# A change to a kernel

A Trainium2 kernel in raw Bass. Each change is traced through the code before it is run; then its result is given, and at the end why.

## The inputs

From the reference program:

~~~python
D_MODEL = 2048
BATCH = 1
SEQ = 512
DEPTH = 1
DEC_BATCH = 8
DEC_SEQ = 1
PAST_LEN = 4096
PAGE_SIZE = 128
EPS = 1e-6
NEG_INF = -1e30
MIX_WIDTH = D_MODEL
A_GROUPS = 4
A_DIM = 128
A_WIDTH = A_GROUPS * A_DIM
CHUNK = 128
B_HEADS = 16
B_KV_HEADS = 2
B_HEAD_DIM = 64
GQA = B_HEADS // B_KV_HEADS
B_WIDTH = B_HEADS * B_HEAD_DIM
B_KV_WIDTH = B_KV_HEADS * B_HEAD_DIM
WINDOW = 128
N_BUCKETS = 32
MAX_DISTANCE = 128
C_HEADS = 4
C_QK_DIM = 64
C_V_DIM = 128
C_QK_WIDTH = C_HEADS * C_QK_DIM
C_WIDTH = C_HEADS * C_V_DIM
MLSTM_CHUNK = 64
IN_SPLITS = (A_WIDTH, A_WIDTH, B_WIDTH, B_KV_WIDTH, B_KV_WIDTH,
             C_QK_WIDTH, C_QK_WIDTH, C_WIDTH, C_WIDTH, C_HEADS, C_HEADS)
IN_WIDTH = sum(IN_SPLITS)
IN_OFFSETS = tuple(int(o) for o in np.cumsum(IN_SPLITS)[:-1])
D_FF = 5632
CONV_W = 3
kernel_name = "hybrid_sgu_swa_mlstm_convffn_step"
~~~

The reference program's inputs, by name, type and shape:

~~~text
x_prompt: float32 [1, 512, 2048]
x_sample: float32 [8, 1, 2048]
cache_swa_k: float32 [1, 8, 128, 2, 64]
cache_swa_v: float32 [1, 8, 128, 2, 64]
state_mlstm_C: float32 [1, 8, 4, 64, 128]
state_mlstm_n: float32 [1, 8, 4, 64]
state_mlstm_m: float32 [1, 8, 4]
state_ffn_conv: float32 [1, 8, 2, 11264]
rel_bias: float32 [32, 16]
norm1: float32 [1, 2048]
w_in: float32 [1, 2048, 3848]
a_v_gain: float32 [1, 512]
a_spatial_w: float32 [1, 4, 128, 128]
a_spatial_b: float32 [1, 4, 128]
b_q_gain: float32 [1, 64]
b_k_gain: float32 [1, 64]
b_sinks: float32 [1, 16]
c_gate_bias: float32 [1, 8]
c_h_gain: float32 [1, 512]
w_out: float32 [1, 2048, 2048]
norm2: float32 [1, 2048]
w_up: float32 [1, 2048, 11264]
ffn_conv_w: float32 [1, 3, 11264]
ffn_conv_b: float32 [1, 11264]
w_down: float32 [1, 5632, 2048]
~~~

## The kernel

This version passes the check below. Parts that the changes do not touch are left out, as marked.

~~~python
from contextlib import ExitStack
import numpy as np
import concourse.bass as bass
from concourse import mybir
F32 = mybir.dt.float32
F32R = mybir.dt.float32r
ACT = mybir.ActivationFunctionType
ALU = mybir.AluOpType
AX_X = mybir.AxisListType.X
P = 128
D = 2048
KC = D // P
T = 512
S = 8
N = T + S
NH = N // 2
NB = T // P
EPS = 1e-6
NEG = -1e30
IN_W = 3848
FF = 5632
F2 = 2 * FF
FC = FF // P
GC = 4
# ... lines 25 to 31 stand in the diff
U_OUT = Z_N
U_FFN = U_OUT + KC
U_GRP = 2 * GC
U_ALL = U_FFN + NG * (U_GRP + GC)
U_LAST = U_ALL - U_GRP - 2 * GC
def bucket_of(dist):
    n = max(dist, 0)
    if n < NBUCKET // 2:
        return n
    large = NBUCKET // 2 + int(np.float32(np.log(np.float32(n) / np.float32(16))) / np.log(8.0) * 16)
    return min(large, NBUCKET - 1)
# ... lines 43 to 48 left out
def hybrid_layer(nc, io):
# ... lines 50 to 52 left out
    class Region:
        def __init__(self, start, size):
            self.start, self.end, self.at = start, start + size, start
        def again(self):
            return Region(self.start, self.end - self.start)
        def take(self, name, shape, dt=F32):
            size = int(np.prod(shape[1:])) * 4
            size = (size + 31) // 32 * 32
            assert self.at + size <= self.end, (name, self.at + size - self.end)
            t = nc.alloc_sbuf_tensor_at(name, shape, dt, offset=self.at)
            self.at += size
            return t
    ACTB = 2 * KC * N * 4
    XB = KC * N * 4
    keep = Region(base, limit - base - 2 * ACTB - XB)
    r_act = Region(keep.end, ACTB)
    r_z = Region(r_act.end, ACTB)
    r_x = Region(r_z.end, XB)
    ident = keep.take("ident", [P, P])
    ones = keep.take("ones", [P, P])
    pairones = keep.take("pairones", [P, P])
    causal = keep.take("causal", [P, P])
    vrow = keep.take("vrow", [48, P])
    vecs = keep.take("vecs", [P, 48])
# ... lines 77 to 79 left out
    r_rs2 = Region(keep.at, N * 4)
# ... lines 81 to 104 left out
    zT = z1.take("zT", [P, Z_N, N])
# ... lines 106 to 108 left out
    xT = r_x.take("xT", [P, KC, N])
    ctx.enter_context(nc.allow_non_contiguous_dma(reason="small states, a few hundred elements"))
    ps = ctx.enter_context(nc.psum_tensor("ps", [P, 8, 512], F32))
# ... lines 112 to 126 left out
    z_free = sem("z_free")
# ... lines 128 to 135 left out
    wg_ready, g_part, g_copied, g_mm = (sem(n) for n in ("wg_ready", "g_part", "g_copied", "g_mm"))
    spilled = sem("spilled")
# ... lines 138 to 146 left out
    def cols_of(w, col):
        return w[:, bass.ds(col, P)].rearrange("(c p) n -> p c n", p=P)
# ... lines 149 to 155 left out
    r_ssq = Region(keep.at, 2 * N * 4)
# ... lines 157 to 161 left out
    cX = r_x.again()
    gi = cX.take("gi", [4, 8, N])
    cH = Region(gi_start := r_x.start, 6 * N * 4)
# ... lines 165 to 175 left out
    emts = z1.take("emts", [P, 32])
    kws = z1.take("kws", [P, 2, S])
    ns = z1.take("ns", [P, 2 * S])
    nq = z1.take("nq", [P, 2, S])
    hs = z1.take("hs", [P, 3, 32])
    m0 = z1.take("m0", [4, S])
    gs = z1.take("gs", [4, 2, S])
    dsq = z1.take("dsq", [P, 18, S])
    dvar = z1.take("dvar", [P, 18, S])
    w00 = z1.take("w00", [P, 4])
# ... lines 186 to 206 stand in the diff
    s_s = bS.take("s_s", [P, 129])
    bias_s = bS.take("bias_s", [P, P])
    p_t = bS.take("p_t", [P, P])
    kv8 = bS.take("kv8", [8, 2, P])
    ktb = bS.take("ktb", [P, P])
    sinkbc = z1.take("sinkbc", [P, 16])
    mxn = z1.take("mxn", [P, 4, 2, 4])
    bsink = z1.take("bsink", [P, 1])
    mx8 = z1.take("mx8", [P, 4])
    ax = r_act.again().take("ax", [P, 2, 8, N], F32R)
    r_bx = Region(r_act.start + ACTB // 2, ACTB // 2)
# ... lines 218 to 232 left out
    par_rows = Region(fA.at, 2 * GC * P * 4).take("par_rows", [20, 2, GC * P])
# ... lines 234 to 238 left out
    TT = 11
    TROWS = (S + 2) * TT
    trow = fZ.take("trow", [TROWS, 2 * FC // TT, P])
    sems = {}
    def s(name):
        if name not in sems:
            sems[name] = sem(name)
        return sems[name]
    bias_in = [sem("bias_in0"), sem("bias_in1")]
    begins = sem("begins")
# ... lines 249 to 254 stand in the diff
    STEPS, AHEAD = 32, 3
    ROUNDS = STEPS + AHEAD + 4
    FREE_ROUNDS = (5, 8, 12, 18, 25)
    DENSE = [m for m in range(ROUNDS) if m not in FREE_ROUNDS]
    assert len(DENSE) == 2 * KC + 2
    dense_in = {m: d for d, m in enumerate(DENSE)}
    x_early = 11
    EARLY_STORES = 12
    DIAG = [0, 512, 896, 1152]
    SCORE_AT = [(5, 0), (6, 0), (7, 0), (6, 384)]
    USED_IN = 4 + 4 * Z_N
# ... lines 266 to 269 left out
        def __call__(self, ins):
            self.n += 1
            ins.then_inc(self.sem, 1)
            self.eng.wait_ge(self.sem, self.n)
    out_count = [0]
    def store(eng, dst, src):
        out_count[0] += 16
        eng.dma_start(dst, src).then_inc(out_done, 16)
    def begun(eng):
        eng.sem_inc(begins)
# ... lines 280 to 317 stand in the diff
            for k in range(4):
                pe.wait_ge(w_lo, q0 + (k + 1))
                if before is not None:
                    before(k)
                tile_mm(k, bank, whi, wlo)
        def tile_mm(k, bank, w_h, w_l, x_h=None, x_l=None, ready=None):
            x_h, x_l = x_h or act_hi, x_l or act_lo
            for kind, (w, x) in enumerate(((w_h, x_h), (w_h, x_l), (w_l, x_h))):
                if ready is not None:
                    ready(k, kind)
# ... lines 328 to 335 left out
        def turn_x(i):
            pe.wait_ge(x_in[i], 16)
            for cg_ in range(4):
# ... lines 339 to 341 left out
                for c in range(4):
                    t = nc.tensor.transpose(ps[:, idx % XB5, c * P:(c + 1) * P],
                                            xtok[:, i, (4 * cg_ + c) * P:(4 * cg_ + c + 1) * P], ident[:])
# ... lines 345 to 355 left out
        nc.tensor.transpose(ps[:, 7, 0:42], vrow[0:42, :], ident[0:42, 0:42]).then_inc(vec_tr, 1)
# ... lines 357 to 362 left out
        for c in range(KC):
            t = nc.tensor.transpose(ps[:, 5, c * S:(c + 1) * S], xtok[0:S, 4, c * P:(c + 1) * P], ident[0:S, 0:S])
# ... lines 365 to 370 left out
        pe.wait_ge(z_free, 1)
# ... lines 372 to 386 left out
        mm.then_inc(g_mm, 1)
# ... lines 388 to 395 left out
        pe.wait_ge(z_free, 2)
        unit_mm(4, 2, before=turn_norm)
        with pe.Fori(1, (SLICE0 + 1) // 2) as i:
            for u in range(2):
                pe.wait_ge(z_free, i * 2 + (u + 1))
                unit_mm(i * 8 + 4 * u, 2 * u)
        def keys_and_values(g):
            for i in range(2):
                h = 2 * (g - SLICE0) + i
                for j in range(NB):
                    nc.tensor.transpose(ps[:, 4 + i, j * P:(j + 1) * P], zT[:, Z_CV + h, j * P:(j + 1) * P], ident[:])
            for j in range(NB):
                t = nc.tensor.transpose(ps[:, 6, j * P:(j + 1) * P], zT[:, Z_CK + g - SLICE0, j * P:(j + 1) * P], ident[:])
            if g > SLICE0:
                for h in range(4):
                    t = nc.tensor.transpose(ps[0:S, 7, h * P:(h + 1) * P], zT[:, Z_CV + h, T:N], ident[:])
                return t
            pe.wait_ge(s("c_rows"), 1)
            for j in range(NB):
                nc.tensor.transpose(ps[:, 7, 4 * j:4 * j + 4], gi[:, 2, j * P:(j + 1) * P], ident[0:4, 0:4])
                nc.tensor.transpose(ps[:, 7, 16 + 4 * j:20 + 4 * j], gi[:, 5, j * P:(j + 1) * P], ident[0:4, 0:4])
# ... lines 417 to 424 left out
        def scores(h):
            r, t2 = 64 * (h % 2), h // 2
            nc.tensor.matmul(ps[:, 4, :], sel[:, h, :], gi[:, 6, 0:T], start=True, stop=True)
            for j in range(NB):
                b, at = SCORE_AT[j]
                mm = nc.tensor.matmul(ps[:, b, at:at + T - j * P], zT[r:r + 64, Z_CK + t2, j * P:(j + 1) * P],
                                      zT[r:r + 64, Z_CQ + t2, j * P:T], start=True, stop=True)
            return mm
        def outputs(h):
# ... lines 434 to 438 left out
            if h == 0:
                for hp in range(2):
                    mm = nc.tensor.transpose(ps[0:S, 7, hp * P:(hp + 1) * P], kws[:, hp, :], ident[:])
# ... lines 442 to 448 left out
        def outer(hp):
            pe.wait_ge(s("c_vm"), 2 * hp + 2)
            for q in range(2):
                for half in range(2):
                    mm = nc.tensor.matmul(ps[64 * q:64 * q + 64, 4 + half, :], k8[:, hp * P + 64 * q:hp * P + 64 * q + 64],
                                          vm[:, q, half * 512:half * 512 + 512], start=True, stop=True)
            return mm
        def memory_out():
            for h in range(4):
                r = 64 * (h % 2)
                for b in range(S):
                    nc.tensor.matmul(ps[:, 4 + h % 2, S * h + b:S * h + b + 1], cst[r:r + 64, 2 * b + h // 2, :],
                                     zT[r:r + 64, Z_CQ + h // 2, T + b:T + b + 1], start=True, stop=True)
                mm = nc.tensor.matmul(ps[:, 4 + h % 2, 64 + S * h:64 + S * (h + 1)], ones[r:r + 64, :],
                                      nq[r:r + 64, h // 2, :], start=True, stop=True)
            return mm
        def late(g):
            if g == 21:
                for b, squares in ((4, nsq), (5, nsqa)):
                    pe.wait_ge(s("row_sq"), b - 3)
                    for c in range(4):
                        mm = nc.tensor.matmul(ps[0:4, b, :], band[:, 3 - c:7 - c], squares[:, c, :],
                                              start=(c == 0), stop=(c == 3))
                pe.wait_ge(s("ws_in"), 16)
                for c in range(4):
                    mm = nc.tensor.transpose(ps[:, 6, c * P:(c + 1) * P], ws[:, c, :], ident[:])
                for j in range(NB):
                    mm = nc.tensor.transpose(ps[:, 7, j * P:(j + 1) * P], zT[:, Z_BV, j * P:(j + 1) * P], ident[:])
            if g in (22, 23):
# ... lines 478 to 493 stand in the diff
                mm = nc.tensor.matmul(ps[:, 7, 8 * S:18 * S], pairones[:], dsq[:, 8:18, :], start=True, stop=True)
            if g == 29:
                pe.wait_ge(s("a_wst"), 1)
                for c in range(4):
                    for j in range(NB):
                        mm = nc.tensor.matmul(ps[:, 4 + c, j * P:(j + 1) * P], vnt[:, j, c, :], wst[:, c, :],
                                              start=True, stop=True)
            return mm
        def slice_pe(g):
            if g > SLICE0:
# ... lines 504 to 510 left out
                mm = late(g)
            mm.then_inc(slice_mm, 1)
        def new_keys():
            pe.wait_ge(slice_read, Z_N - 1 - SLICE0)
            pe.wait_ge(z_free, Z_N + 1)
            nc.tensor.transpose(ps[:, 0, 0:P], zT[:, Z_BK, T - P:T], ident[:])
            nc.tensor.transpose(ps[0:S, 0, 128:256], zT[:, Z_BK, T:N], ident[:])
            nc.tensor.transpose(ps[0:S, 0, 256:384], zT[:, Z_BV, T:N], ident[:])
            for c in range(4):
                t = nc.tensor.transpose(ps[0:S, 1, c * P:(c + 1) * P], zT[:, Z_AV + c, T:N], ident[:])
            t.then_inc(s("b_t"), 1)
# ... lines 522 to 528 stand in the diff
        def dense(d):
            u, k = U_OUT + d // 4, d % 4
            late, tile, half = d >= 2 * KC, 2 * (d // 4) + k % 2, k // 2
            if half == 0:
                if tile == 0:
                    pe.wait_ge(s("b_kv"), 1)
                elif tile == 1:
                    pe.wait_ge(z_free, Z_N + 2)
                elif tile < KC + 2:
                    pe.wait_ge(s("o_half"), tile - 1)
                else:
                    pe.wait_ge(z_free, Z_N + 1 + tile - KC)
# ... lines 541 to 553 left out
        def sample(m):
            if m == 2:
                pe.wait_ge(slice_read, LAST_SLICE - SLICE0 + 1)
                pe.wait_ge(s("kc_in"), 16 * 4)
                for b in range(S):
                    t = nc.tensor.transpose(ps[:, 4 + b // 4, (b % 4) * P:(b % 4 + 1) * P], kc_[:, b, :], ident[:])
# ... lines 560 to 566 left out
            if m == 4:
                pe.wait_ge(s("b_s8_read"), 1)
                nc.tensor.transpose(ps[:, 7, 0:P], s_t[:], ident[:]).then_inc(s("b_s8t"), 1)
            if m == 6:
                pe.wait_ge(s("b_p8"), 1)
                nc.tensor.transpose(ps[:, 7, 0:P], s_s[:, 0:P], ident[:]).then_inc(s("b_p8t"), 1)
# ... lines 573 to 578 left out
        def qk(n):
# ... lines 580 to 582 left out
            for r in range(2):
                keys = zT[64 * r:64 * r + 64, Z_BK, 0:T] if u // 4 == r else kd[64 * r:64 * r + 64, :]
                mm = nc.tensor.matmul(ps[:, 4 + r, lo:256], zT[64 * r:64 * r + 64, Z_BQ + u, i * P:(i + 1) * P],
                                      keys[:, (i - 1) * P + lo:(i + 1) * P], start=True, stop=True)
            mm.then_inc(s("b_qk"), 1)
        def turn(n):
# ... lines 589 to 591 left out
            for r in range(2):
                for kb in range(0 if n % 4 else 1, 2):
                    t = nc.tensor.transpose(ps[:, 6, (2 * r + kb) * P:(2 * r + kb + 1) * P],
                                            sx[:, n % 4, r, kb * P:(kb + 1) * P], ident[:])
# ... lines 596 to 616 left out
        with pe.Fori(1, KC // 2) as j:
            for k in range(4):
                if k < 2:
                    pe.wait_ge(z_free, j * 2 + (Z_N + 1 + k))
                pe.wait_ge(w_lo, j * 4 + (4 * U_LATE + k + 1))
                half_tile(k, k // 2, bx)
        def up_mm(q0, bank, before=None):
            for k in range(4):
                pe.wait_ge(w_lo, q0 + (k + 1))
                if before is not None:
                    before(k)
                tile_mm(k, bank, whi, wlo, h2_hi, h2_lo)
        def down_mm(q0, d0, x_hi=g_hi, x_lo=g_lo):
            for k in range(4):
# ... lines 631 to 639 left out
                yield k
# ... lines 641 to 647 left out
        def turn_params(grp, d0):
# ... lines 649 to 652 left out
            for c in range(2 * GC):
                t = nc.tensor.transpose(ps[:, 6, 20 * c:20 * c + 20], par_rows[:, c // GC, (c % GC) * P:(c % GC + 1) * P],
                                        ident[0:20, 0:20])
            t.then_inc(s("par_turn"), 1)
        def up_units(q0, use0, j, before=None, params=None):
            for u in range(2):
                pe.wait_ge(z_free, use0 + (2 * j + u + 1))
                up_mm(q0 + 4 * u, 2 * u, before if u == 0 else None)
                if before is not None and u == 0:
                    sum_squares()
                if params is not None and u == (0 if before is None else 1):
# ... lines 664 to 680 left out
        def turn_tail():
            pe.wait_ge(z_free, U_FFN + 8 * NG + 2)
            for r in range(2 * FC // TT):
                tails = ztail[:, TT * r:TT * r + TT, :].rearrange("p t s -> p (t s)")
                t = nc.tensor.transpose(ps[0:TROWS, 2 + r // 4, (r % 4) * P:(r % 4 + 1) * P], tails, ident[:])
            t.then_inc(s("t_turn"), 1)
        def turn_y(dt):
# ... lines 688 to 690 left out
            for j in range(NB):
                t = nc.tensor.transpose(ps[:, dt % 2, j * P:(j + 1) * P], xT[:, dt, j * P:(j + 1) * P], ident[:])
            t.then_inc(s("y_turn"), 1)
            if dt % 4 == 3:
# ... lines 695 to 698 left out
                for c in range(4):
                    t = nc.tensor.transpose(ps[0:S, 2 + q % 2, c * P:(c + 1) * P], xT[:, 4 * q + c, T:N], ident[:])
# ... lines 701 to 720 left out
    def _(act):
        link = Chain(act, chain_a)
# ... lines 723 to 739 left out
        def square(i, n=P):
            nc.scalar.activation(xtok[0:n, i, :], xtok[0:n, i, :], ACT.Square, accum_out=small[0:n, i:i + 1]).then_inc(s("x_sq"), 1)
# ... lines 742 to 751 left out
        for i, c in enumerate(K_ORDER):
            nc.scalar.activation(act_hi[:, c, :], xT[:, c, :], ACT.Copy, scale=vecs[:, G1 + c:G1 + c + 1]).then_inc(h_hi, 1)
# ... lines 754 to 772 left out
        nc.scalar.activation(small[:, 16:21], small[:, 8:13], ACT.Sqrt).then_inc(var_a, 1)
# ... lines 774 to 789 left out
        def values(g):
            for i in range(2):
                nc.scalar.activation(vtok[:, :, 2 * (g - SLICE0) + i, 0:P], ps[:, 4 + i, :].rearrange("p (j n) -> p j n", j=NB),
                                     ACT.Copy).then_inc(s("c_v_read"), 1)
                yield
            if g > SLICE0:
                nc.scalar.activation(v8[:], ps[0:S, 7, :], ACT.Copy).then_inc(s("c_v_read"), 1)
        def decays(h):
# ... lines 798 to 805 left out
            yield
        def outputs(h):
            nc.scalar.activation(qab[:], ps[:, 6, :], ACT.Abs).then_inc(s("c_abs"), 1)
            yield
# ... lines 810 to 816 left out
        def after_heads():
            act.wait_ge(z_free, Z_AV + 4 + 2)
            link(nc.scalar.activation(zT[:, Z_AV:Z_AV + 4, :], zT[:, Z_AV:Z_AV + 4, :], ACT.Gelu))
            yield
            act.wait_ge(s("c_head"), 4)
            for q in range(2):
                act.dma_start(cst[64 * q:64 * q + 64, :, :],
                              io["state_mlstm_C"].rearrange("l b (k two) d e -> two d (l b k) e", two=2)[q])\
                    .then_inc(s("c_in"), 16)
            nc.scalar.activation(nsq[:], zT[:, Z_CV:Z_CV + 4, 0:T], ACT.Square).then_inc(s("row_sq"), 1)
            yield
            nc.scalar.activation(nsqa[:], zT[:, Z_AV:Z_AV + 4, 0:T], ACT.Square).then_inc(s("row_sq"), 1)
        def late(g):
            if g == 21:
                nc.scalar.activation(zT[:, Z_BV, 0:T], ps[:, 7, :], ACT.Copy).then_inc(s("b_vt"), 1)
                nc.scalar.activation(wst[:].rearrange("p g n -> p (g n)"), ps[:, 6, :], ACT.Copy).then_inc(s("a_wt_read"), 1)
# ... lines 833 to 841 stand in the diff
                abs8.then_inc(s("c_abs8"), 1)
                for q in range(2):
                    store(act, io["n_sample"].rearrange("l b (k two) d -> two d (l b k)", two=2)[q], ns[64 * q:64 * q + 64, :])
                    act.dma_start(io["C_sample"].rearrange("l b (k two) d e -> two d (l b k) e", two=2)[q],
                                  cst[64 * q:64 * q + 64, :, :]).then_inc(s("cst_out"), 16)
                act.dma_start(bbc[:], bass.AP(tensor=asb.tensor, offset=asb.offset, ap=[[0, P], [P, 4], [1, P]])).then_inc(s("a_in"), 16)
            if g in (27, 28):
                for i in range(2):
# ... lines 850 to 861 stand in the diff
                nc.scalar.activation(dsq[:, 0:4, :], zT[:, Z_CV:Z_CV + 4, T:N], ACT.Square)
                nc.scalar.activation(dsq[:, 4:18, :], zT[:, Z_AV:Z_AV + 14, T:N], ACT.Square).then_inc(s("dec_sq"), 1)
            if g == 28:
                gate_act(Z_AU)
        def gate_act(first):
            act.wait_ge(z_free, first + 2 + 2)
            nc.scalar.activation(zT[:, first:first + 2, :], zT[:, first:first + 2, :], ACT.Gelu).then_inc(s("a_gelu"), 1)
        def slice_act(g):
            act.wait_ge(slice_mm, g - SLICE0 + 1)
            if g < SLICE0 + 2:
                yield from values(g)
            elif g < SLICE0 + 10:
                h = (g - SLICE0 - 2) // 2
                yield from (outputs(h) if (g - SLICE0) % 2 else decays(h))
                if g == 20:
                    yield from after_heads()
            else:
                yield from late(g)
# ... lines 880 to 887 left out
        def out_hi(d):
            u, k = U_OUT + d // 4, d % 4
            q_hi(4 * u + k, k, u % 2, OUT_RAW + 64 * ((u - U_OUT) // 2 + 1))
        for g in range(SLICE0, LAST_SLICE):
            work = slice_act(g)
            next(work, None)
            for k in range(4):
                u = g + 2
                if u < U_OUT:
                    q_hi(4 * u + k, k, u % 2, 16 * (u // 2) + 16)
# ... lines 898 to 903 stand in the diff
        for c in range(4):
            act.wait_ge(s("c_mix"), c + 1)
            mix_hi(Z_CO + c, c, "c_hi")
        new_keys()
        gate_act(Z_AU + 2)
        for c in range(4):
            if c == 2:
                out_hi(4)
            act.wait_ge(s("a_mix"), c + 1)
            mix_hi(Z_AU + c, 4 + c, "a_hi")
# ... lines 914 to 929 left out
        def exps(n):
            lo = 0 if n % 4 else P
            act.wait_ge(s("b_sc"), n + 1)
            for r in range(2):
                e = nc.scalar.activation(sx[:, n % 4, r, lo:257], sx[:, n % 4, r, lo:257], ACT.Exp, scale=-1.0,
# ... lines 935 to 944 left out
        def late_hi(u):
# ... lines 946 to 949 left out
            nc.scalar.activation(bx[:, 0, u, :], zT[:, Z_BQ + u, :], ACT.Copy).then_inc(s("b_hi"), 1)
# ... lines 951 to 960 left out
        def residual(n, u, tile):
            act.wait_ge(z_free, n + (Z_N + 3))
            nc.scalar.activation(ssq[:, u, :], xT[:, tile, :].rearrange("p a n -> p (a n)"), ACT.Square).then_inc(s("o_sq"), 1)
# ... lines 964 to 980 left out
        def norm_root(n, j):
            act.wait_ge(s("o_mean"), 1)
            nc.scalar.activation(rs2[:], rs2[:], ACT.Sqrt).then_inc(s("o_root"), 1)
# ... lines 984 to 1002 left out
        def ffn_group_act(q1, pair0, n0, grp, with_down, ends=False):
# ... lines 1004 to 1008 left out
            due = {} if with_down or ends else {(1, 3): [(norm_root, 0)]}
# ... lines 1010 to 1017 left out
            for u in range(1, units + (0 if ends else 1)):
                for k in range(4):
# ... lines 1020 to 1022 left out
                    for step, j in due.get((u, k), []):
# ... lines 1024 to 1044 left out
    def _(dve):
        link = Chain(dve, chain_v)
        mult, add, sub, mx = ALU.mult, ALU.add, ALU.subtract, ALU.max
        tt, stt, ts = nc.vector.tensor_tensor, nc.vector.scalar_tensor_tensor, nc.vector.tensor_scalar
        dve.nop().then_inc(z_free, 2)
# ... lines 1050 to 1053 left out
        def square(i):
            link(nc.vector.tensor_tensor_reduce(out=xtok[:, i, :], in0=xtok[:, i, :], in1=xtok[:, i, :], scale=1.0,
                                                scalar=0.0, op0=mult, op1=add, accum_out=small[:, i:i + 1]))
        for idx in range(1, 16, 2):
# ... lines 1058 to 1061 left out
            if idx == 7:
                dve.wait_ge(vec_tr, 1)
                nc.vector.tensor_copy(vecs[:, 0:42], ps[:, 7, 0:42]).then_inc(vec_ev, 1)
# ... lines 1065 to 1071 left out
        tt(wgs[:, :, 0:S], wg_raw[:], vecs[:, G1:G1 + KC].rearrange("p (c a) -> p c a", a=1).broadcast_to([P, KC, S]), mult)\
# ... lines 1073 to 1075 left out
        for i, c in enumerate(K_ORDER):
            dve.wait_ge(h_hi, i + 1)
            stt(out=act_lo[:, c, :], in0=xT[:, c, :], scalar=vecs[:, G1 + c:G1 + c + 1], in1=act_hi[:, c, :].bitcast(F32),
# ... lines 1079 to 1082 left out
        nc.vector.tensor_scalar(small[:, 8:13], small[:, 0:5], 1.0 / D, EPS, mult, add).then_inc(var_v, 1)
        dve.wait_ge(var_a, 1)
        link(nc.vector.reciprocal(small[:, 24:29], small[:, 16:21]))
        dve.wait_ge(const_made, 1)
        for i in range(NB):
            ts(xjunk[:, i * P:(i + 1) * P], ident[:], small[:, 24 + i:25 + i], None, mult)
        ts(xjunk[0:S, 512:512 + S], ident[0:S, 0:S], small[0:S, 28:29], None, mult).then_inc(rs_diag, 1)
# ... lines 1090 to 1093 left out
        def read_pairs(first, last):
            with dve.Fori(first, last) as i:
                for u in range(2):
                    dve.wait_ge(w_used, i * 8 + (4 * u + 8))
                    tt(zT[:, bass.ds(i * 2 + u, 1), :].rearrange("p a (h n) -> p (a h) n", h=2), pair(2 * u),
                       halves(rs1[:]), mult).then_inc(z_free, 1)
# ... lines 1100 to 1103 left out
        dve.wait_ge(g_mm, 1)
# ... lines 1105 to 1108 left out
        link(ts(gf[rf, 0, :], gf[rf, 0, :], gbf[rf, :], None, add))
        stt(out=gf[rf, 1, :], in0=gf[rf, 0, :], scalar=-1.0, in1=gf[rf, 0, :], op0=mult, op1=mx).then_inc(s("c_fabs"), 1)
        link(ts(gi[:, 0, :], gi[:, 0, :], gbi[:], None, add))
# ... lines 1112 to 1116 left out
        link(nc.vector.tensor_tensor_scan(gf[rf, 1, 0:T], gf[rf, 0, 0:T], gf[rf, 3, 0:T], 0.0, mult, add))
# ... lines 1118 to 1122 left out
        link(tt(gi[:, 4, :], gi[:, 1, :], gi[:, 3, :], add))
# ... lines 1124 to 1131 left out
        def keys(t2):
# ... lines 1133 to 1140 left out
            if t2 == 1:
                dve.wait_ge(s("n_in"), 32)
                link(tt(kws[:], zT[:, Z_CK:Z_CK + 2, T:N], cs[:, :, 0:S], mult))
                n_kb = ns[:].rearrange("p (b k) -> p k b", k=2)
                link(tt(n_kb, n_kb, cs[:, :, S:2 * S], mult))
                link(tt(n_kb, n_kb, kws[:], add))
                link(tt(nq[:], zT[:, Z_CQ:Z_CQ + 2, T:N], n_kb, mult))
            dve.wait_ge(s("c_v_read"), (2, 5)[t2])
        def scores(h):
            if h == 0:
                dve.wait_ge(out_done, 32)
            tt(tmpm[:].rearrange("p (j n) -> p j n", j=NB), ps[:, 4, :].rearrange("p (j n) -> p j n", j=NB),
               causal[:].rearrange("p (j n) -> p j n", j=1).broadcast_to([P, NB, P]), add).then_inc(s("c_masked"), 1)
# ... lines 1154 to 1158 left out
        def outputs(h):
# ... lines 1160 to 1165 left out
            link(nc.vector.reciprocal(den[:], den[:]))
            tt(zT[:, Z_CV + h, 0:T], ps[:, 5, :], den[:], mult).then_inc(s("c_head"), 1)
        def late(g):
            if g == 21:
                for b in (4, 5):
                    o = ts(head_rows[:, b - 4, :], ps[0:4, b, :], 1.0 / P, EPS, mult, add)
                o.then_inc(s("row_var"), 1)
                dve.wait_ge(s("row_root"), 1)
                link(nc.vector.reciprocal(head_rows[:], head_rows[:]))
                dve.wait_ge(s("a_wt_read"), 1)
            if g in (22, 23):
                tile, gain = ((Z_CV, GCH), (Z_AV, GAV))[g - 22]
                for c in range(4):
                    stt(out=zT[:, tile + c, 0:T], in0=zT[:, tile + c, 0:T], scalar=vecs[:, gain + c:gain + c + 1],
                        in1=ps[:, 4 + c, :], op0=mult, op1=mult)
            if g in (24, 25):
                for half in range(2):
                    c_v = cst[:].rearrange("p (b k) e -> p k b e", k=2)[:, g - 24, 4 * half:4 * half + 4, :]
                    link(tt(c_v, c_v, ps[:, 4 + half, :].rearrange("p (b e) -> p b e", b=4), add))
            if g in (23, 24):
                for q in range(2):
                    h = 2 * (g - 23) + q
                    tt(vm[:, q, :].rearrange("p (b e) -> p b e", b=S),
                       v8[:, h * P:(h + 1) * P].rearrange("p (a e) -> p a e", a=1).broadcast_to([S, S, P]),
                       ident[0:S, 0:S].rearrange("p (b a) -> p b a", a=1).broadcast_to([S, S, P]), mult)\
                        .then_inc(s("c_vm"), 1)
            if g == 22:
                dve.wait_ge(s("c_in"), 32)
                for hp in range(2):
                    c_v = cst[:].rearrange("p (b k) e -> p k b e", k=2)[:, hp, :, :]
                    link(tt(c_v, c_v, cs[:, hp, S:2 * S].rearrange("p (b a) -> p b a", a=1).broadcast_to([P, S, P]), mult))
            if g == 26:
                dve.wait_ge(s("c_abs8"), 1)
                link(tt(hs[:, 1, :], hs[:, 0, :], emts[:], mx))
                link(nc.vector.reciprocal(hs[:, 2, :], hs[:, 1, :]))
                for q in range(2):
# ... lines 1202 to 1208 stand in the diff
                ts(dvar[:, 0:8, :], ps[:, 7, 0:8 * S].rearrange("p (c b) -> p c b", b=S), 1.0 / P, EPS, mult, add)
                ts(dvar[:, 8:18, :], ps[:, 7, 8 * S:18 * S].rearrange("p (c b) -> p c b", b=S), 1.0 / 64, EPS, mult, add)\
                    .then_inc(s("dec_var"), 1)
                dve.wait_ge(s("dec_root"), 1)
                link(nc.vector.reciprocal(dvar[:], dvar[:]))
                normed = [(Z_CV + c, 1, c, GCH + c) for c in range(4)] + [(Z_AV + c, 1, 4 + c, GAV + c) for c in range(4)]
                normed += [(Z_BK, 1, 8, GBK), (Z_BQ, 8, 10, GBQ)]
                for tile, n, at, gain in normed:
                    o = stt(out=zT[:, tile:tile + n, T:N], in0=zT[:, tile:tile + n, T:N], scalar=vecs[:, gain:gain + 1],
                            in1=dvar[:, at:at + n, :], op0=mult, op1=mult)
                link(o)
            if g == 28:
                dve.wait_ge(s("a_in"), 32)
                for c in range(4):
                    o = ts(asmp[:, c, :], zT[:, Z_AV + c, T:N], w00[:, c:c + 1], bbc[:, c, 0:1], mult, add)
            if g == 29:
                dve.wait_ge(s("a_gelu"), 2)
                tt(zT[:, Z_AU:Z_AU + 4, T:N], zT[:, Z_AU:Z_AU + 4, T:N], asmp[:], mult)
                for c in range(4):
                    link(tt(amix[:].rearrange("p (j n) -> p j n", j=NB), ps[:, 4 + c, :].rearrange("p (j n) -> p j n", j=NB),
                            bbc[:, c:c + 1, :].broadcast_to([P, NB, P]), add))
                    tt(zT[:, Z_AU + c, 0:T], zT[:, Z_AU + c, 0:T], amix[:], mult).then_inc(s("a_mix"), 1)
# ... lines 1231 to 1237 left out
                (outputs if (g - SLICE0) % 2 else scores)(h)
            else:
                late(g)
            dve.drain().then_inc(slice_read, 1)
            dve.wait_ge(slice_read, g - SLICE0 + 1)
        def mix_lo(tile, c, name):
            tt(ax[:, 1, c, :], zT[:, tile, :], ax[:, 0, c, :].bitcast(F32), sub).then_inc(s(name), 1)
        def low_of_c():
            for c in range(4):
                dve.wait_ge(s("c_hi"), c + 1)
# ... lines 1248 to 1255 stand in the diff
                low_of_c()
            slice_dve(u)
        for r in range(2):
            o = nc.vector.tensor_copy(kd[64 * r:64 * r + 64, :], zT[64 - 64 * r:128 - 64 * r, Z_BK, 0:T])
        o.then_inc(s("b_kd"), 1)
        link(nc.vector.memset(qb_[:], 0.0))
        for kv in range(2):
            for q in range(2):
                o = nc.vector.tensor_copy(
                    qb_[64 * kv:64 * kv + 64, :, :].rearrange("p b (u q) -> p q u b", q=2)[:, q, 4 * kv:4 * kv + 4, :],
                    zT[64 * q:64 * q + 64, Z_BQ + 4 * kv:Z_BQ + 4 * kv + 4, T:N])
# ... lines 1267 to 1269 left out
        def sample(m):
            if m == 4:
                link(ts(s_s[:, P:P + 1], bsink[:], -1.0, None, mult))
                dve.wait_ge(s("b_s8t"), 1)
                nc.vector.tensor_tensor_reduce(out=s_s[:, 0:P], in0=ps[:, 7, 0:P], in1=bias_s[:], scale=-0.125,
                                               scalar=s_s[:, P:P + 1], op0=add, op1=ALU.min, accum_out=mx8[:, 0:1])                    .then_inc(s("b_max8"), 1)
            if m == 5:
                dve.wait_ge(s("b_exp8"), 1)
                link(nc.vector.reciprocal(mx8[:, 3:4], mx8[:, 2:3]))
                ts(s_s[:, 0:P], s_s[:, 0:P], mx8[:, 3:4], None, mult).then_inc(s("b_p8"), 1)
            if m == 7:
                dve.wait_ge(s("b_o8"), 1)
                for kv in range(2):
                    for q in range(2):
                        o = nc.vector.tensor_copy(
                            zT[64 * q:64 * q + 64, Z_BQ + 4 * kv:Z_BQ + 4 * kv + 4, T:N],
                            ps[64 * kv:64 * kv + 64, 7, 0:P].rearrange("p (b u q) -> p q u b", q=2, u=8)[:, q, 4 * kv:4 * kv + 4, :])
                o.then_inc(s("b_o8_read"), 1)
        def score(n):
# ... lines 1289 to 1293 left out
            nc.vector.tensor_copy(sx[:, b, :, 256], sinkbc[:, 2 * u:2 * u + 2])
            dve.wait_ge(s("b_qk"), n + 1)
            for r in range(2):
                o = nc.vector.tensor_tensor_reduce(
                    out=sx[:, b, r, lo:256], in0=ps[:, 4 + r, lo:256], in1=bst[:, u % 2, r, lo:256], scale=-0.125,
                    scalar=sinkbc[:, 2 * u + r:2 * u + r + 1], op0=add, op1=ALU.min, accum_out=mxn[:, b, r, 0:1])
            o.then_inc(s("b_sc"), 1)
        def scale(n):
            b, lo = n % 4, 0 if n % 4 else P
            dve.wait_ge(s("b_exp"), n + 1)
            link(nc.vector.reciprocal(mxn[:, b, :, 3], mxn[:, b, :, 2]))
            for r in range(2):
                o = ts(sx[:, b, r, lo:256], sx[:, b, r, lo:256], mxn[:, b, r, 3:4], None, mult)
            o.then_inc(s("b_prob"), 1)
        def read_o(n):
            u, i = n // 4, n % 4
            dve.wait_ge(s("b_o"), n + 1)
            nc.vector.tensor_copy(zT[:, Z_BQ + u, i * P:(i + 1) * P], ps[:, 7, 0:P]).then_inc(s("b_of"), 1)
        def add_half(d):
# ... lines 1313 to 1319 left out
            tt(x, pair(2 * (tile % 2)), x, add).then_inc(s("o_half"), 1)
        def late_lo(u):
            dve.wait_ge(s("b_hi"), u + 1)
            tt(bx[:, 1, u, :], zT[:, Z_BQ + u, :], bx[:, 0, u, :].bitcast(F32), sub).then_inc(s("b_lo"), 1)
        for m in range(ROUNDS + 1):
# ... lines 1325 to 1333 left out
            d = dense_in.get(m - 1)
# ... lines 1335 to 1339 left out
        def residual(i, u):
# ... lines 1341 to 1343 left out
            nc.vector.tensor_copy(gain2[:, u:u + 1], vecs[:, bass.ds(n + G2, 1)])
            dve.wait_ge(w_used, i * 4 + (4 * U_LATE + 7 + u))
            x2 = xT[:, tile, :].rearrange("p a (h n) -> p (a h) n", h=2)
            tt(x2, pair(2 * u), x2, add).then_inc(z_free, 1)
            dve.wait_ge(z_free, n + (Z_N + 3))
            dve.wait_ge(s("o_sq"), n + 1)
            tt(ssum[:], ssum[:], ssq[:, u, :], add).then_inc(s("o_sum"), 1)
# ... lines 1351 to 1362 left out
        ts(halves(rs2[:]), pair(4), 1.0 / D, EPS, mult, add).then_inc(s("o_mean"), 1)
        dve.nop().then_inc(s("d_add"), 2)
        dve.wait_ge(s("o_root"), 1)
        link(nc.vector.reciprocal(rs2[:], rs2[:]))
        def ffn_group_dve(u0, n0, d0, base, tail, with_down, ends=False):
# ... lines 1368 to 1372 left out
            def read(n, half, unit, j):
                z, name, bank = ((zg, "f_zg", 0), (za, "f_za", 2))[half]
                dve.wait_ge(w_used, u0 * 4 + (4 * unit + 8))
# ... lines 1376 to 1378 left out
                nc.vector.tensor_copy(ztail[:, bass.ds(tail(half, j), 1), :].rearrange("p a n -> p (a n)"), z[:, T:])\
                    .then_inc(z_free, 1)
            def conv(n, half, j):
# ... lines 1382 to 1385 left out
                for tap, from_col in ((1, 1), (0, 0)):
                    stt(out=c_[:, T:N], in0=old[:, tap, :], scalar=par[:, 16 + tap:17 + tap], in1=c_[:, T:N],
                        op0=mult, op1=add)
                    ins = stt(out=c_[:, 0:T], in0=z[:, from_col:from_col + T], scalar=par[:, 16 + tap:17 + tap],
                              in1=c_[:, 0:T], op0=mult, op1=add)
# ... lines 1391 to 1406 left out
            def down(m, k):
# ... lines 1408 to 1410 left out
                tt(x2, pair(4 + 2 * (k % 2)), x2, add).then_inc(s("d_add"), 1)
# ... lines 1412 to 1438 left out
        for e in range(16):
            dve.wait_ge(w_used, 4 * (U_ALL - GC) + e + 5)
            x2 = halves(xT[:, e, :])
            tt(x2, pair(4 + 2 * (e % 2)), x2, add).then_inc(s("d_add"), 1)
# ... lines 1443 to 1446 left out
    def _(pool):
        link = Chain(pool, chain_p)
        link(nc.gpsimd.memset(ident[:], 0.0))
        link(nc.gpsimd.affine_select(out=ident[:], in_=ident[:], compare_op=ALU.not_equal, fill=1.0, base=0,
# ... lines 1451 to 1456 left out
        for rows in range(2):
            cols = ident[:].rearrange("p (q m) -> p q m", q=4)[:, :, 4 * rows:4 * rows + 4]
            to = gsel[:, 32 * rows:32 * rows + 4]
            link(nc.gpsimd.tensor_tensor(to, cols[:, 0], cols[:, 1], ALU.add))
            for q in (2, 3):
                link(nc.gpsimd.tensor_tensor(to, to, cols[:, q], ALU.add))
        pool.sem_inc(s("gsel_made"), 1)
        link(nc.gpsimd.memset(pairones[:], 0.0))
        for q in range(2):
            link(nc.gpsimd.memset(pairones[64 * q:64 * q + 64, 64 * q:64 * q + 64], 1.0))
        link(nc.gpsimd.memset(causal[:], 0.0))
        link(nc.gpsimd.affine_select(out=causal[:], in_=causal[:], compare_op=ALU.is_ge, fill=NEG, base=0,
                                     pattern=[[1, P]], channel_multiplier=-1))
        for h in range(4):
            link(nc.gpsimd.tensor_copy(sel[:, h, :], ident[0:4, h:h + 1].broadcast_to([4, P])))
# ... lines 1472 to 1478 left out
        split_pairs(0, Z_N // 2)
# ... lines 1480 to 1486 left out
        for k in range(4):
            split(U_OUT, k)
            if k == 0:
                pool.wait_ge(s("c_sig"), 1)
                pool.wait_ge(slice_read, 27 - SLICE0 + 1)
            nc.gpsimd.tensor_tensor(zT[:, Z_CO + k, :], zT[:, Z_CV + k, :], zT[:, Z_CO + k, :], ALU.mult)                .then_inc(s("c_mix"), 1)
        for c in range(4):
            pool.wait_ge(s("a_hi"), c + 1)
            nc.gpsimd.tensor_tensor(ax[:, 1, 4 + c, :], zT[:, Z_AU + c, :], ax[:, 0, 4 + c, :].bitcast(F32), ALU.subtract)                .then_inc(s("a_lo"), 1)
        for k in range(4):
            split(U_OUT + 1, k)
        split_pairs(Z_N // 2 + 1, U_ALL // 2)
    @block.sync
    def _(sp):
# ... lines 1501 to 1510 left out
        load_pair([cols_of(w_in, COL_C), cols_of(w_in, COL_C + P)], None)
# ... lines 1512 to 1516 left out
            sp.dma_start(ns[64 * q:64 * q + 64, :],
                          io["state_mlstm_n"].rearrange("l b (k two) d -> two d (l b k)", two=2)[q]).then_inc(s("n_in"), 16)
        sp.dma_start(io["ffn_conv_sample"][0, :, 0, :], io["state_ffn_conv"][0, :, 1, :]).then_inc(s("conv_moved"), 16)
        load_pair([cols_of(w_in, COL_C + 2 * P), cols_of(w_in, COL_C + 3 * P)], 4)
        sp.wait_ge(x_ev_a, 8)
        sp.wait_ge(x_ev_v, 9)
        sp.dma_start(spill, xT[:].rearrange("p c n -> p (c n)")).then_inc(spilled, 16)
        asw = io["a_spatial_w"]
        sp.dma_start(ws[:], asw.rearrange("l g t s -> t (l g) s")).then_inc(s("ws_in"), 16)
        sp.dma_start(w00[:], bass.AP(tensor=asw.tensor, offset=asw.offset, ap=[[0, P], [P * P, 4], [1, 1]])).then_inc(s("a_in"), 16)
# ... lines 1527 to 1534 stand in the diff
            sp.wait_ge(w_lo, split)
            for k in range(4):
                row = (4 + 4 * (k // 2) if late else (12, 0)[k // 2]) * P
                src = w_out[row:row + 4 * P, bass.ds(col + (k % 2) * P, P)].rearrange("(c p) n -> p c n", p=P)
                sp.dma_start(rawq(k, u), src).then_inc(raw_in[u], 16)
        for v in range(2):
            load_out(v, 2 * P * v, False, 4 * (U_OUT + v) - 4)
        def bias_tile(u):
            for a in range(P // BR):
                sp.dma_start(bst[BR * a:BR * a + BR, u % 2, :, :],
# ... lines 1545 to 1561 left out
        sp.wait_ge(s("rel_out"), 16)
# ... lines 1563 to 1582 left out
        def params_of(name, col):
            flat = {"state_ffn_conv": "l b j f -> (l b j) f", "ffn_conv_w": "l j f -> (l j) f", "ffn_conv_b": "l f -> l f"}
            return io[name].rearrange(flat[name]).rearrange("r (h f) -> r h f", h=2)[:, :, bass.ds(col, GC * P)]
        def load_group(grp, col, split, with_down):
            def up(j):
                return [cols_of(w_up, col + j * P), cols_of(w_up, col + (FF + j * P))]
# ... lines 1589 to 1594 left out
            for rows, name in (((0, 16), "state_ffn_conv"), ((16, 19), "ffn_conv_w"), ((19, 20), "ffn_conv_b")):
                sp.dma_start(par_rows[rows[0]:rows[1], :, :], params_of(name, col)).then_inc(s("par_in"), 16)
            if with_down:
                load_pair(up(0), split)
                load_pair([down_of(col - GC * P, m) for m in (0, 1)], split + 8, True)
                load_pair([down_of(col - GC * P, m) for m in (2, 3)], split + 16, True)
# ... lines 1601 to 1649 left out
~~~

## The check

Each version is built for the chip and then run in the instruction-level simulator with its race detector on. The run must end, and the outputs must be finite and agree with the reference within bounds. A version can fail by a data race, a semaphore race, a deadlock, NaN or inf, wrong values, a read of memory that it has not written, or a refusal by the build. The simulator fills memory that was never written with NaN and refuses most reads of bytes that still belong to an earlier tile. The race detector takes semaphore waits and drains, with what follows from them, as order. Queue order serves between TensorE's matmuls and transposes, except in the row-tile case below; on another engine it does not order a compute instruction's write after an earlier compute instruction's read, whatever the distance. It also counts as data races, when nothing orders them, two engines on one PSUM bank and 32-partition quadrant, reads included; two matmuls from different row tiles of one tiling mode into one bank and quadrant; and two Pool instructions in which different Q7 cores both read or both write the same 16 partitions, the cores being counted from each operand's start partition. A wait on an engine's compute instruction covers its earlier compute instructions. Most reads of SBUF or PSUM bytes last written under another tensor's name are refused, padding included.

## Change 1, to the kernel above

~~~diff
--- before.py
+++ after.py
@@ -25,7 +25,7 @@
 NG = FC // GC
 WINDOW = 128
 NBUCKET = 32
-Z_CQ, Z_CK, Z_CV, Z_CO, Z_AV, Z_BK, Z_BV, Z_BQ, Z_AU, Z_N = 0, 2, 4, 8, 12, 16, 17, 18, 26, 30
+Z_CQ, Z_CK, Z_CV, Z_AV, Z_BK, Z_BV, Z_BQ, Z_CO, Z_AU, Z_N = 0, 2, 4, 8, 12, 13, 14, 22, 26, 30
 COL_C, COL_AV, COL_BK, COL_BQ, COL_AU, COL_G = 2304, 512, 2048, 1024, 0, 3840
 SLICE0 = 11
 K_ORDER = [4 * c + k for k in range(4) for c in range(4)]
@@ -186,21 +186,23 @@
     asmp = z1.take("asmp", [P, 4, S])
     nX = r_x.again()
     nsq = nX.take("nsq", [P, 4, T])
-    nvar = nX.take("nvar", [P, 2, T])
     head_rows = nX.take("head_rows", [4, 2, T])
     cst = nX.take("cst", [P, 2 * S, P])
+    nX = Region(r_x.end - 8704, 8704)
     nsqa = Region(nX.at, 8192).take("nsqa", [P, 4, T])
     vnt = Region(nX.at, 8192).take("vnt", [P, NB, 4, P])
     vm = nX.take("vm", [8, 2, S * P])
     def tiles_of_z(first, count):
         return Region(r_z.start + first * N * 4, count * N * 4)
+    nsqb = [tiles_of_z(Z_AU + i, 1).take(f"nsqb{i}", [P, T]) for i in range(2)]
+    nvar = [tiles_of_z(Z_AU + 2 + i, 1).take(f"nvar{i}", [P, T]) for i in range(2)]
     vtb = zT[:, Z_BV, 0:T].rearrange("p (j n) -> p j n", j=NB)
     amix = tiles_of_z(1, 1).take("amix", [P, T])
     kd = tiles_of_z(0, 1).take("kd", [P, T])
     bst = tiles_of_z(4, 2).take("bst", [P, 2, 2, 256])
     pt = tiles_of_z(6, 2).take("pt", [P, 2, 512])
-    sx = tiles_of_z(8, 4).take("sx", [P, 4, 2, 257])
-    bS = tiles_of_z(12, 4)
+    sx = tiles_of_z(Z_CO, 4).take("sx", [P, 4, 2, 257])
+    bS = tiles_of_z(Z_AV, 4)
     kct = bS.take("kct", [P, S, P])
     qb_ = bS.take("qb_", [P, S, 16])
     s_t = bS.take("s_t", [P, P])
@@ -249,6 +251,7 @@
     slice_mm = sem("slice_mm")
     slice_read = sem("slice_read")
     XB5 = 5
+    NORM_QUARTER = 1
     OUT_RAW = 16 * (Z_N // 2)
     RAW_MORE = 48 * (KC // 2)
     U_LATE = U_OUT + KC // 2
@@ -280,38 +283,40 @@
     def heads_of(ap, q):
         return ap.rearrange("p (k q b) -> p q k b", q=2, b=S)[:, q]
     LAST_SLICE = 29
-    NORM_SLICES = {24: (0, 1), 25: (2, 3), 26: (4, 5), 27: (6,), 28: (7, 8)}
+    NORMS = 9
     def b_tile(k):
         return (Z_BQ + k - 1, GBQ) if k else (Z_BK, GBK)
-    def squares_act(act, g):
-        for k in NORM_SLICES.get(g, ()):
-            act.wait_ge(z_free, b_tile(k)[0] + 3)
-            if k >= 2:
-                act.wait_ge(s("norm_var"), k - 1)
-            nc.scalar.activation(nsq[:, k % 2, :], zT[:, b_tile(k)[0], 0:T], ACT.Square).then_inc(s("norm_sq"), 1)
-    def roots_act(act, g):
-        for k in NORM_SLICES.get(g, ()):
-            act.wait_ge(s("norm_var"), k + 1)
-            nc.scalar.activation(nvar[:, k % 2, :], nvar[:, k % 2, :], ACT.Sqrt).then_inc(s("norm_root"), 1)
-    def norms_pe(pe, g):
-        for k in NORM_SLICES[g]:
-            pe.wait_ge(s("norm_sq"), k + 1)
-            mm = nc.tensor.matmul(ps[:, 6 + k % 2, :], pairones[:], nsq[:, k % 2, :], start=True, stop=True)
-        return mm
-    def norms_dve(dve, g, link):
-        for k in NORM_SLICES.get(g, ()):
-            if k >= 2:
-                dve.wait_ge(s("norm_out"), k - 1)
-            nc.vector.tensor_scalar(nvar[:, k % 2, :], ps[:, 6 + k % 2, :], 1.0 / 64, EPS,
-                                    ALU.mult, ALU.add).then_inc(s("norm_var"), 1)
-        for k in NORM_SLICES.get(g, ()):
-            tile, gain = b_tile(k)
-            dve.wait_ge(s("norm_root"), k + 1)
-            link(nc.vector.reciprocal(nvar[:, k % 2, :], nvar[:, k % 2, :]))
-            nc.vector.scalar_tensor_tensor(out=zT[:, tile, 0:T], in0=zT[:, tile, 0:T], scalar=vecs[:, gain:gain + 1],
-                                           in1=nvar[:, k % 2, :], op0=ALU.mult, op1=ALU.mult)\
-                .then_inc(s("norm_out"), 1)
-            dve.wait_ge(s("norm_out"), k + 1)
+    norm_of = {b_tile(k)[0] + 2: k for k in range(NORMS)}
+    def square_act(act, k):
+        if k == 0:
+            act.wait_ge(s("rel_out"), 16)
+            act.wait_ge(g_mm, 1)
+        act.wait_ge(z_free, b_tile(k)[0] + 3)
+        if k >= 2:
+            act.wait_ge(s("norm_mm"), k - 1)
+        nc.scalar.activation(nsqb[k % 2][:], zT[:, b_tile(k)[0], 0:T], ACT.Square).then_inc(s("norm_sq"), 1)
+    def root_act(act, k):
+        act.wait_ge(s("norm_var"), k + 1)
+        nc.scalar.activation(nvar[k % 2][:], nvar[k % 2][:], ACT.Sqrt).then_inc(s("norm_root"), 1)
+    def norm_pe(pe, u):
+        k = norm_of[u]
+        pe.wait_ge(z_free, u + 2)
+        pe.wait_ge(s("norm_sq"), k + 1)
+        nc.tensor.matmul(ps[:, 2 * ((u + 1) % 2), :], pairones[:], nsqb[k % 2][:], start=True, stop=True)\
+            .then_inc(s("norm_mm"), 1)
+    def norm_dve(dve, u, link):
+        k = norm_of[u]
+        tile, gain = b_tile(k)
+        var = nvar[k % 2]
+        dve.wait_ge(s("norm_mm"), k + 1)
+        if k >= 2:
+            dve.wait_ge(s("norm_out"), k - 1)
+        nc.vector.tensor_scalar(var[:], ps[:, 2 * ((u + 1) % 2), :], 1.0 / 64, EPS, ALU.mult, ALU.add)\
+            .then_inc(s("norm_var"), 1)
+        dve.wait_ge(s("norm_root"), k + 1)
+        link(nc.vector.reciprocal(var[:], var[:]))
+        nc.vector.scalar_tensor_tensor(out=zT[:, tile, 0:T], in0=zT[:, tile, 0:T], scalar=vecs[:, gain:gain + 1],
+                                       in1=var[:], op0=ALU.mult, op1=ALU.mult).then_inc(s("norm_out"), 1)
     @block.tensor
     def _(pe):
         def unit_mm(q0, bank, before=None):
@@ -478,16 +483,14 @@
                 for c in range(4):
                     mm = nc.tensor.matmul(ps[:, 4 + c, :], sel[:, c, :], head_rows[:, g - 22, :], start=True, stop=True)
             if g in (24, 25):
-                outer(g - 24)
+                mm = outer(g - 24)
             if g == 26:
-                memory_out()
+                mm = memory_out()
             if g in (27, 28):
                 for i in range(2):
                     for j in range(NB):
-                        nc.tensor.transpose(ps[:, 4 + i, j * P:(j + 1) * P],
-                                            zT[:, Z_AV + 2 * (g - 27) + i, j * P:(j + 1) * P], ident[:])
-            if g in NORM_SLICES:
-                mm = norms_pe(pe, g)
+                        mm = nc.tensor.transpose(ps[:, 4 + i, j * P:(j + 1) * P],
+                                                 zT[:, Z_AV + 2 * (g - 27) + i, j * P:(j + 1) * P], ident[:])
             if g == 27:
                 pe.wait_ge(s("dec_sq"), 1)
                 nc.tensor.matmul(ps[:, 7, 0:8 * S], ones[:], dsq[:, 0:8, :], start=True, stop=True)
@@ -522,7 +525,9 @@
         slice_pe(SLICE0)
         for u in range(SLICE0 + 1, Z_N):
             pe.wait_ge(z_free, u + 1)
-            unit_mm(4 * u, 2 * (u % 2))
+            if u - 1 in norm_of:
+                pe.wait_ge(s("norm_var"), norm_of[u - 1] + 1)
+            unit_mm(4 * u, 2 * (u % 2), before=lambda k: norm_pe(pe, u) if k == NORM_QUARTER and u in norm_of else None)
             if u == Z_N - 1:
                 new_keys()
             slice_pe(u)
@@ -833,9 +838,6 @@
                 act.wait_ge(s("row_var"), 1)
                 nc.scalar.activation(head_rows[:], head_rows[:], ACT.Sqrt).then_inc(s("row_root"), 1)
                 yield
-            if g == 22:
-                nc.scalar.activation(zT[:, Z_CO:Z_CO + 4, :], zT[:, Z_CO:Z_CO + 4, :], ACT.Sigmoid).then_inc(s("c_sig"), 1)
-                yield
             if g == 26:
                 for q in range(2):
                     abs8 = nc.scalar.activation(heads_of(hs[:, 0, :], q), heads_of(ps[:, 4 + q, 64:96], q), ACT.Abs)
@@ -850,12 +852,13 @@
                     v = nc.scalar.activation(vnt[:, :, 2 * (g - 27) + i, :], ps[:, 4 + i, :].rearrange("p (j n) -> p j n", j=NB), ACT.Copy)
                 v.then_inc(s("a_vt_read"), 1)
                 yield
-            roots_act(act, g)
             if g == 27:
                 act.wait_ge(s("dec_var"), 1)
                 nc.scalar.activation(dvar[:], dvar[:], ACT.Sqrt).then_inc(s("dec_root"), 1)
+                yield
+                act.wait_ge(z_free, Z_CO + 4 + 2)
+                nc.scalar.activation(zT[:, Z_CO:Z_CO + 4, :], zT[:, Z_CO:Z_CO + 4, :], ACT.Sigmoid).then_inc(s("c_sig"), 1)
             yield
-            squares_act(act, g + 1)
             if g == 26:
                 act.wait_ge(s("c_num8_read"), 1)
                 act.wait_ge(z_free, Z_BQ + 8 + 2)
@@ -898,6 +901,10 @@
                 else:
                     out_hi(k)
                 next(work, None)
+                if k == 1 and g + 1 in norm_of:
+                    root_act(act, norm_of[g + 1])
+                if k == 2 and g + 2 in norm_of:
+                    square_act(act, norm_of[g + 2])
             for _ in work:
                 pass
         act.wait_ge(w_used, USED_IN)
@@ -1202,7 +1209,6 @@
                     o = tt(zT[:, Z_CV:Z_CV + 4, T:N].rearrange("p (k q) b -> p q k b", q=2)[:, q],
                            heads_of(ps[:, 4 + q, 0:32], q), heads_of(hs[:, 2, :], q), mult)
                 o.then_inc(s("c_num8_read"), 1)
-            norms_dve(dve, g, link)
             if g in (27, 28):
                 dve.wait_ge(s("a_vt_read"), g - 26)
             if g == 27:
@@ -1248,8 +1254,10 @@
                 mix_lo(Z_CO + c, c, "c_lo")
         slice_dve(SLICE0)
         for u in range(SLICE0 + 1, Z_N):
-            if u == Z_BQ + 6:
+            if u == Z_CO:
                 dve.wait_ge(s("rel_out"), 16)
+            if u in norm_of:
+                norm_dve(dve, u, link)
             dve.wait_ge(w_used, 4 * u + 8)
             tt(halves(zT[:, u, :]), pair(2 * (u % 2)), halves(rs1[:]), mult).then_inc(z_free, 1)
             if u == Z_N - 1:
@@ -1527,8 +1535,8 @@
         sp.wait_ge(s("rel_read"), 1)
         sp.dma_start(bias_rows, brow[:].rearrange("h (a w) -> h a w", a=1).broadcast_to([16, BR + 1, 384]))\
             .then_inc(s("rel_out"), 16)
-        for a, b, col, unit in ((2, 6, COL_C, Z_CQ), (6, 8, COL_AV, Z_AV), (8, 9, COL_BK, Z_BK),
-                                (9, 13, COL_BQ, Z_BQ), (13, 15, COL_AU, Z_AU)):
+        for a, b, col, unit in ((2, 4, COL_C, Z_CQ), (4, 6, COL_AV, Z_AV), (6, 7, COL_BK, Z_BK),
+                                (7, 11, COL_BQ, Z_BQ), (11, 13, COL_C + 8 * P, Z_CO), (13, 15, COL_AU, Z_AU)):
             with sp.Fori(a, b) as i:
                 load_pair([cols_of(w_in, i * (2 * P) + (col + (u - unit) * P)) for u in range(2)], i * 8 - 4)
         def load_out(u, col, late, split):
~~~

### Trace

1. The diff, hunk by hunk.
 - Tile map: CO moves from 8..11 to 22..25, AV to 8..11, BK to 12, BV to 13, BQ to 14..21. AU stays at 26..29.
 - r_x: `nvar` leaves, so `head_rows` and `cst` move down 4096 bytes. The second `nX` is pinned at `r_x.end - 8704`. `nsqb` goes to tiles 26/27, `nvar` to 28/29. `sx` follows Z_CO and `bS` follows Z_AV.
 - The norm helpers are rewritten. `norm_mm` is new, and the PSUM bank becomes `2 * ((u + 1) % 2)`.
 - PE `late` returns `mm` from each branch. The PE loop gains a `norm_var` wait and a `before` hook.
 - ACT: Sigmoid moves from slice 22 to 27. `root_act` sits at k == 1 and `square_act` at k == 2.
 - DVE: `norms_dve` becomes `norm_dve` before the unit read, and the `rel_out` wait moves to u == 22.
 - SP: the column ranges are reordered.

2. Weight columns, `i * 2P + col + (u - unit) * P`.
 - i=4 is AV: 1024+512-1024 = 512. i=6 is BK: 1536+2048-1536 = 2048, with BV at 2176. i=7 is BQ: 1792+1024-1792 = 1024.
 - i=11 is CO: 2816+(2304+1024)-2816 = 3328, which is COL_C plus 8 tiles, where CO lies after CQ, CK and CV. i=13 is AU: 0.
 - The ranges 2..15 have no gap.

3. Multi-tile spans.
 - `zT[:, Z_AV:Z_AV + 14, T:N]` covers 8..21: four AV, BK, BV and eight BQ, in the order that `dvar` indices 4..17 expect. Its wait `Z_BQ + 8 + 2` = 24 is reached when tile 21 is read (z_free = tile + 3).
 - Gelu waits for 14, which is tile 11. Sigmoid waits for 28, which is tile 25. Both match.

4. Space in r_x, 33280 bytes.
 - `nsq` is 0..8192, `head_rows` 8192..12288, `cst` 12288..20480. The pinned region starts at 24576, the offset where `nX.at` stood before, so `vm`, `nsqa` and `vnt` do not move.
 - Does `cst`, now lower, hit live `gi` (16640 bytes, row 6 at 12480)? The cst DMA follows `act.wait_ge(s("c_head"), 4)`, after the last head's scores and outputs. Stores from the earlier buffers are covered by `dve.wait_ge(out_done, 32)` in `scores(0)`.
 - `head_rows` is first written in slice 21, on four partitions. Placements of `v8` and `k8` are left out, so the use of 8192..12288 between slices 21 and 24 cannot be closed fully.

5. `norm_of` = {14:0, 16:1, 17:2, ..., 23:8}. PSUM at u=14:
 - Unit 14 accumulates in banks 0/1 and the norm matmul writes bank 2. Unit 13 used banks 2/3, and `pe.wait_ge(z_free, u + 2)` = 16 means that unit 13 is read.
 - DVE reads bank 2 before `norm_var`. Unit 15 enters bank 2 only after `norm_var` >= 1.
 - At u=17 (k=2) the bank is 0 and unit 18 waits for norm_var 3. At u=23 (k=8) the bank is 0 and unit 24 waits for 9.
 - The open accumulation groups are in other banks, so the matmul's clearing of written-bits touches none of them.

6. Does the chain of waits cycle? Take u=17, k=2.
 - ACT issues the square in iteration 15. It needs z_free 18 (tile 15 read) and norm_mm 1, from unit 14, already passed.
 - PE in unit 17, quarter 1, needs z_free 19 (tile 16 read) and norm_sq 3. Both are upstream.
 - DVE `norm_dve(17)` runs after `slice_dve(16)`. It waits for norm_mm 3, writes `norm_var`, then waits for the root.
 - ACT issues that root in iteration 16 at k == 1, after three `next(work)` calls. The weights of quarters 0 and 1 of unit 17 were issued in iteration 15.
 - u=16 (k=1): the square in iteration 14 needs tile 14, which DVE reads after `norm_dve(14)`. That needs the root from iteration 13. No cycle.

7. Could `slice_dve(u-1)` need an ACT part behind the root?
 - Slice 21: `row_root` comes in the first part, before any yield. Slice 22: ACT owes DVE nothing new.
 - Slice 20: DVE needs the `outputs` part. ACT's own `c_head` wait is met by `slice_dve(20)`, which needs no root of norm 21. The PE's `row_sq` waits sit in slice 21, after unit 21's norm.
 - Slices 13 to 20 pass through `decays` and `outputs`, whose bodies are partly left out. The printed lines show two segments in `outputs` and a trailing yield in `decays`. Three calls come before the root, and nothing printed needs a fourth.

8. Buffer reuse.
 - `nsqb[k % 2]` is rewritten after `norm_mm` >= k-1, so the matmul of k-2 is complete. `nvar[k % 2]` is rewritten after `norm_out` >= k-1, so the product of k-2 is complete. The reciprocal is linked and the root is waited for by `norm_root`.
 - Does unit 28 overwrite `nvar[0]` while the k=8 product still reads it? `slice_dve(23)` ends with `dve.drain().then_inc(slice_read, 1)` and a wait, which orders it.
 - Tile 26 after `nsqb[0]`: DVE waited for norm_mm 9 before reading unit 23.

9. First use of tiles 26..29, which once held early data.
 - ACT waits for `rel_out` 16 and `g_mm` 1 before the k=0 square. It has also passed `slice_mm` for slice 12, covering earlier PE reads.
 - DVE's first `nvar` write follows norm_mm 1, behind that square, so the same order reaches it. This also covers tiles below 22 from u=14 on, whatever early buffer depended on the old wait at 24.
 - Can `rel_out` hang? SP issues its DMA before pair 2 is loaded, so it does not depend on unit 14.
 - PE and ACT read only written bytes: 512 columns of each, under `nsqb` and `nvar`. When z tiles 26..29 are rewritten, all 520 columns are written as `zT`.

10. Readers of normalised tiles.
 - ACT's square of a BQ tile reads columns 0:T before DVE's in-place product, ordered through `norm_mm`.
 - `kd` copies and the `new_keys` transposes come after drained slices. The BV transposes in slice 21 touch tile 13, long since read. Columns T:N are normalised separately in slice 27.

11. Removed waits and the Sigmoid.
 - Banks 6/7 no longer serve norms. The dsq matmuls in slice 27 use bank 7, last read by ACT in slice 21 before `a_wt_read`, which DVE waits for.
 - `c_sig` is now raised in iteration 27. Pool waits for it only after `split(U_OUT, 0)`, whose `out_hi` is in iteration 28, so no circle forms. Pool also waits for slice 27, and CV was normalised in slice 22.
 - Every `late` branch on PE leaves `mm` bound for `slice_mm`.

12. `sx` (4*2*257*4 = 8224 bytes) fits in four tiles of 2080. It aliases CO and `bS` aliases AV, the same logical tiles as before, so waits tied to those tiles keep their meaning.

13. Weighing. No printed line gives a fault. The riskiest new access is the norm matmul into the idle projection bank, closed by `pe.wait_ge(z_free, u + 2)` and by the `norm_var` wait before the next unit. Next is the first write of tile 26, closed by `rel_out`, `g_mm` and `slice_mm`. What remains is in unprinted lines: the number of ACT segments in the head slices, and placements in r_x. The forecast is a pass.

Verdict before the run: it passes the check (chance of passing: 80 in 100).

### Result

The version passed the check.

## Why change 1 passed

A near version failed with a data race:

~~~text
RaceCondition: Single-core race (core 0)
READ(vnt_115) without proper synchronization with prior op WRITE(xT_82) that updates spilled to 32, but this READ only waited on spilled >= 16. The prior op is SDMA packets on HWDGE queue of SP (qSPDynamicHW) engines 0,1,2,3,4,5,6,7,8,9,10,11,12,13,14,15 (#54 on engine 0).
Prior Instruction I-11386 :  SP DMACopy wait:S[cst_out]>=32 out=[dt.float32@xT_82_set:[[8320, 128], [1, 5720]]] in=[dt.float32@x_spill_set:[[8320, 128], [1, 5720]]] queue=qSPDynamicHW mode=Copy oob_is_err=True cce_op=AluOpType.bypass single_packet=False ant_dge_precooked=True  update:S[spilled]+=16
[cut]
~~~

From that version to this one:

~~~diff
--- before.py
+++ after.py
@@ -189,4 +189,5 @@
     head_rows = nX.take("head_rows", [4, 2, T])
     cst = nX.take("cst", [P, 2 * S, P])
+    nX = Region(r_x.end - 8704, 8704)
     nsqa = Region(nX.at, 8192).take("nsqa", [P, 4, T])
     vnt = Region(nX.at, 8192).take("vnt", [P, NB, 4, P])
~~~

The risk is in `r_x`. After spilling `xT`, a DMA restores part of it. The message shows it waiting for `S[cst_out]>=32` and writing 5720 elements per partition. That is `x_early = 11` tiles of 520, so bytes 0 to 22880 if it starts at tile 0, as is likely. Nothing makes it wait for readers of `vnt`.

Dropping `nvar` moves the end of `cst` from 24576 to 20480. In the near version `vnt` follows at 20480 to 28672 and shares 2400 bytes with the restored tiles. The reported `READ(vnt_115)` had waited only for `spilled >= 16`, while the restore raises it to 32. The reader is likely the slice 29 matmul on `vnt[:, j, c, :]`; the message does not name it.

`nX = Region(r_x.end - 8704, 8704)` puts `nsqa`, `vnt` and `vm` at 33280 - 8704 = 24576, above 22880. Before the change `nvar`'s 4096 bytes kept them there. `cst` ends at 20480, inside the restored span, but the wait on `cst_out` covers its stores. The deciding rule, that an SP DMA's write and an engine's later read of the same bytes need an ordering wait, comes from the task's account of the race detector and from the message; the byte ranges come from the code.

On a chip. No chip run of this version is shown, and a pass in the simulator leaves that open.

The trace in hindsight. The forecast was right. Step 4 decided it: `vm`, `nsqa` and `vnt` stay at 24576. It never weighed those bytes against the early restore of 22880, and step 13 named the norm matmul in the idle bank as the riskiest access, so the pass's real guard went unnamed. Step 11 is false in "last read by ACT in slice 21": slices 22 and 23 fill `ps[:, 4 + c, :]`, banks 4 to 7, and DVE reads bank 7 until slice 23, whose end is covered by `dve.drain().then_inc(slice_read, 1)`. Step 4 left `v8` and `k8` open and step 7 rested on partly unprinted ACT bodies; the run settles both for the simulator only.

To carry over. When a buffer is removed from a bump-allocated region that aliases a spilled tensor, recompute each later buffer's byte range and compare it with the part that an early reload writes, and with what that reload waits for.
